# A change to a kernel

A Trainium2 kernel in Tile. Each change is traced through the code before it is run; then its result is given, and at the end why.

## The inputs

From the reference program:

~~~python
D_MODEL = 2048
BATCH = 1
SEQ = 1024
DEPTH = 1
ATTN_HEAD_DIM = 64
ATTN_WIDTH = D_MODEL // 2
ATTN_HEADS = ATTN_WIDTH // ATTN_HEAD_DIM
ATTN_KV_HEADS = ATTN_HEADS // 4
ATTN_GROUP = ATTN_HEADS // ATTN_KV_HEADS
ATTN_KV_COLS = ATTN_KV_HEADS * ATTN_HEAD_DIM
WINDOW = 128
BLOCK = 128
HALO = -(-WINDOW // BLOCK)
N_BUCKETS = 32
MAX_DISTANCE = 128
RET_WIDTH = D_MODEL - ATTN_WIDTH
RET_HEADS = 8
RET_VAL_DIM = RET_WIDTH // RET_HEADS
RET_KEY_DIM = RET_VAL_DIM // 2
RET_QK_COLS = RET_HEADS * RET_KEY_DIM
CHUNK = 128
ROPE_BASE = 10000.0
MIX_WIDTH = ATTN_WIDTH + RET_WIDTH
SPLIT_SIZES = (ATTN_WIDTH, ATTN_KV_COLS, ATTN_KV_COLS, ATTN_WIDTH,
               RET_QK_COLS, RET_QK_COLS, RET_WIDTH, RET_WIDTH)
IN_WIDTH = sum(SPLIT_SIZES)
EPS = 1e-6
kernel_name = 'hymba_swa_retention_block'
_drawn_inputs = setup_inputs
def setup_inputs(seed: int = 0) -> dict:
    key = jax.random.key(seed)
    ks = jax.random.split(key, 12)
    f32 = jnp.float32
    x = jax.random.normal(ks[0], (BATCH, SEQ, D_MODEL), f32)
    norm_w = 1.0 + 0.02 * jax.random.normal(ks[1], (DEPTH, D_MODEL), f32)
    w_in = jax.random.normal(ks[2], (DEPTH, D_MODEL, IN_WIDTH), f32) * D_MODEL ** -0.5
    attn_sink = 0.5 * jax.random.normal(ks[3], (DEPTH, ATTN_HEADS), f32)
    rel_bias = 0.1 * jax.random.normal(ks[4], (N_BUCKETS, ATTN_HEADS), f32)
    attn_out_norm_w = 1.0 + 0.02 * jax.random.normal(ks[5], (DEPTH, ATTN_WIDTH), f32)
    scales = jnp.log(2.0 ** (5.0 + jnp.arange(RET_HEADS, dtype=f32)) - 1.0)
    ret_decay_fwd = scales[None] + 0.05 * jax.random.normal(ks[6], (DEPTH, RET_HEADS), f32)
    ret_decay_bwd = scales[None] + 0.05 * jax.random.normal(ks[7], (DEPTH, RET_HEADS), f32)
    ret_gn_w = 1.0 + 0.02 * jax.random.normal(ks[8], (DEPTH, RET_WIDTH), f32)
    w_out = jax.random.normal(ks[9], (DEPTH, MIX_WIDTH, D_MODEL), f32) * MIX_WIDTH ** -0.5
    final_norm_w = 1.0 + 0.02 * jax.random.normal(ks[10], (D_MODEL,), f32)
    return {'x': x, 'norm_w': norm_w, 'w_in': w_in, 'attn_sink': attn_sink,
            'rel_bias': rel_bias, 'attn_out_norm_w': attn_out_norm_w,
            'ret_decay_fwd': ret_decay_fwd, 'ret_decay_bwd': ret_decay_bwd,
            'ret_gn_w': ret_gn_w, 'w_out': w_out, 'final_norm_w': final_norm_w}
def setup_inputs(seed=0):
    import zlib
    import numpy as np
    out = dict(_drawn_inputs(seed))
    spreads = {}
    factors = {'attn_sink': 8.0, 'attn_out_norm_w': 7.398, 'ret_gn_w': 8.0, 'final_norm_w': 2.863}
    for name, (base, spread) in spreads.items():
        noise = np.random.default_rng([zlib.crc32(name.encode()), seed]).standard_normal(out[name].shape)
        drawn = base * np.exp(spread * noise) if base else spread * noise
        out[name] = __import__('jax').numpy.asarray(drawn.astype(out[name].dtype))
    for name, factor in factors.items():
        out[name] = (out[name] * factor).astype(out[name].dtype)
    return out
~~~

## The kernel

This version passes the check below. Parts that the changes do not touch are left out, as marked.

~~~python
from collections import deque
from contextlib import ExitStack
import concourse.bass as bass
import concourse.tile as tile
from concourse import mybir
from concourse._compat import with_exitstack
from concourse.masks import make_identity
F32 = mybir.dt.float32
F32R = mybir.dt.float32r
AF = mybir.ActivationFunctionType
ALU = mybir.AluOpType
PSUM = bass.MemoryType.PSUM
DRAM = bass.MemoryType.DRAM
S, D, E = 1024, 2048, 5632
NK = D // 128
NT = S // 128
EPS = 1e-6
ATT, RET = 0, 1024
NT2 = 6
STD = [("ka", 0), ("va", 0), ("qa", 0), ("qa", 1), ("qa", 2), ("qa", 3)]
FAST = [("ga", 0), ("qk", 0), ("vr", 0), ("gr", 0), ("qk", 1), ("vr", 1), ("gr", 1), ("ga", 1)]
FAST += [("qk", 2), ("vr", 2), ("gr", 2), ("qk", 3), ("vr", 3), ("gr", 3), ("ga", 2), ("ga", 3)]
ROWS = [0, 1, 8, 9, 2, 3, 10, 11, 12, 13, 4, 5, 14, 15, 6, 7]
NS, NF = len(STD), len(FAST)
W_STD = 8 * NS
W_ALL = W_STD + 4 * NF
@with_exitstack
def hybrid_block(ctx: ExitStack, tc: tile.TileContext, a: dict, out: bass.AP):
    nc = tc.nc
    V, A, G, T, SP = nc.vector, nc.scalar, nc.gpsimd, nc.tensor, nc.sync
    dram = ctx.enter_context(tc.tile_pool(name="dram", bufs=1, space=DRAM))
    gd = dram.tile([2048, S], F32, name="gd")
    md = dram.tile([2048, S], F32, name="md")
    mpd = dram.tile([8, 128, 2, S], F32, name="mpd")
    kd = dram.tile([256, S], F32, name="kd")
    vd = dram.tile([4, 128, 8, 64], F32, name="vd")
    br = dram.tile([16, 512], F32, name="br")
    bd = dram.tile([16, 128, 512], F32, name="bd")
    dd = dram.tile([8, 128, 128], F32, name="dd")
    qdd = dram.tile([4, 128, 2, 128], F32, name="qdd")
    rbd = dram.tile([128, S], F32, name="rbd")
    qsd = dram.tile([8, 2, 128, S], F32, name="qsd")
    cd = dram.tile([28, 128, 512], F32, name="cd")
    xd = dram.tile([16, 128, 512], F32, name="xd")
    yd = dram.tile([NF, 4, 128, 512], F32, name="yd")
    rqk = dram.tile([4, 2, 128, S], F32, name="rqk")
    vrd = dram.tile([4, 128, 8, 256], F32, name="vrd")
    cp = ctx.enter_context(tc.tile_pool(name="const", bufs=1))
    hp = ctx.enter_context(tc.tile_pool(name="h", bufs=1))
    wp = ctx.enter_context(tc.tile_pool(name="w", bufs=1))
    com = ctx.enter_context(tc.tile_pool(name="com", bufs=1))
    ps = ctx.enter_context(tc.tile_pool(name="ps", bufs=1, space=PSUM))
    ph_ctx = ctx.enter_context(ExitStack())
    stp = ph_ctx.enter_context(tc.tile_pool(name="start", bufs=1))
    hT = hp.tile([128, 28, 1024], F32R, name="hT")
    ident = cp.tile([128, 128], F32, name="ident")
    nw = cp.tile([128, NK], F32, name="nw")
    ew = cp.tile([128, 16], F32, name="ew")
    nsink = cp.tile([128, 16], F32, name="nsink")
    sink = cp.tile([128, 16], F32, name="sink")
    kdec = cp.tile([128, 16], F32, name="kdec")
    cdec = cp.tile([128, 16], F32, name="cdec")
    rcol = cp.tile([128, 8], F32, name="rcol")
    mhalf = cp.tile([128, 8], F32, name="mhalf")
    ones = cp.tile([128, 2], F32, name="ones")
    cnt = [0]
    phase = [stp]
    def nm(p):
        cnt[0] += 1
        return f"{p}{cnt[0]}"
    pend, given, serial = deque(), {}, {}
    def out_of(pool, shape, dt, tag, bufs):
        n = given[tag] = given.get(tag, -1) + 1
        last = max((k for k, x in enumerate(pend) if x[2][0] == tag and x[2][1] <= n - bufs), default=-1)
        for _ in range(last + 1):
            pend.popleft()[1]()
        t = pool.tile(shape, dt, tag=tag, name=nm(tag + "_"), bufs=bufs)
        serial[t.name] = (tag, n)
        return t
    def store(dst, src, t, then=None, delay=7):
        def go():
            SP.dma_start(dst, src)
            if then is not None:
                then()
        pend.append((pt[0] + delay, go, serial[t.name]))
    def store_now(dst, src, then=None):
        A.dma_start(dst, src)
        if then is not None:
            then()
    def held(t, bufs):
        tag, n = serial[t.name]
        return t
    def flush(everything=False):
        while pend and (everything or pend[0][0] <= pt[0]):
            pend.popleft()[1]()
    def t2(dt=F32):
        return out_of(com, [128, 512], dt, "t2", NT2)
    def et_(tag):
        return out_of(com, [128, 512], F32, tag, 3 if tag == "e2" else 2)
    def rt(dt):
        return wp.tile([128, 512], dt, tag="r", name=nm("r"), bufs=8)
    def wpair(i):
        return w_high(), w_low()
    def w_high():
        return wp.tile([128, 512], F32R, tag="wh", name=nm("wh"), bufs=3)
    def w_low():
        return wp.tile([128, 512], F32R, tag="wl", name=nm("wl"), bufs=3)
    def small(k, tag, bufs=1):
        return phase[0].tile([128, k], F32, tag=tag, name=nm(tag), bufs=bufs)
    def psum(tag, bufs):
        return ps.tile([128, 512], F32, tag=tag, name=nm("ps" + tag), bufs=bufs)
    def pS():
        return psum("ST", 3)
    def pT():
        return psum("ST", 3)
    def pO():
        return psum("O", 1)
    def pM():
        return [psum("Ma", 2), psum("Ma", 2), psum("Mb", 2), psum("Mb", 2)]
    def tt(eng, o, x, y, op):
        eng.tensor_tensor(o, x, y, op)
    def stt(eng, o, x, s, y, op0, op1):
        eng.scalar_tensor_tensor(o, x, s, y, op0, op1)
    def split(o_hi, o_lo, x, eng=None):
        A.copy(o_hi, x)
        tt(eng or V, o_lo, x, o_hi.bitcast(F32), ALU.subtract)
    def rsqrt_small(v, k, tag, bufs=1):
        y = small(k, tag + "y", bufs)
        t = small(k, tag + "t", bufs)
        tt(G, y, v, mhalf[:, :k], ALU.pow)
        newton(t, v, y)
        return y, t
    def newton(t, v, y):
        tt(V, t, v, y, ALU.mult)
        tt(V, t, t, y, ALU.mult)
        V.tensor_scalar(t, t, -0.5, 1.5, ALU.mult, ALU.add)
# ... lines 137 to 152 left out
    def w_src(i):
        if i >= W_ALL:
            i -= W_ALL
            return a["w_out"][(16 * (i // 16) + ROWS[i % 16] if i < 64 else i) % 64]
        if i >= W_STD:
            return a["w_half"][i - W_STD]
        u, j = divmod(i, 8)
        return a["w_in"][8 * u + (j + 7) % 8 if u == NS - 1 else i]
    def w_load(i):
        if i < n_w[0] and i not in wraw and i not in wsp:
            if i < W_STD:
                r = et_("e11")
            elif i < W_ALL:
                r = rt(F32)
            else:
                r = et_(("e11", "e2", "e12", "e2", "e11", "e12", "e2")[(i - W_ALL) % 7])
            SP.dma_start(r, w_src(i))
            wraw[i] = r
    def w_split(i):
        if i < n_w[0] and i not in wsp:
            hi, lo = wpair(i)
            split(hi, lo, wraw.pop(i), G if i < W_ALL else V)
            wsp[i] = (hi, lo)
    jobs, aux, post = deque(), deque(), deque()
    step = [0]
    done = set()
    def pump(queue, n):
        while queue and n > 0:
            g, wait = queue[0]
            if wait is not None:
                if callable(wait):
                    if not wait():
                        return
                elif step[0] < wait:
                    return
            try:
# ... lines 189 to 226 left out
    def drain(queue, until):
        while until not in done:
            if not queue:
                flush(True)
                if until is None or until in done:
                    return
            g, _ = queue[0]
            try:
                queue[0] = (g, next(g))
            except StopIteration:
                queue.popleft()
    xraw, xrest = {}, {}
    def t4():
        return out_of(stp, [128, 1024], F32, "t4", 5)
    def x_load(k):
        if k < NK:
            xraw[k] = t4()
            if k:
                SP.dma_start(xraw[k], a["xT"][k])
            else:
                for z in range(2):
                    SP.dma_start(xraw[k][:, 512 * z : 512 * z + 512], a["xT"][k][:, 512 * z : 512 * z + 512])
    def hx(k, part, c0, c1):
        if k < 14:
            return hT[:, 2 * k + part, c0:c1]
        z = c0 // 512
        return xrest[k, part, z][:, c0 - 512 * z : c1 - 512 * z]
# ... lines 254 to 270 left out
    def setup():
        make_identity(nc, ident)
        SP.dma_start(ew, a["ew"])
        sb = a["attn_sink"]
        SP.dma_start(sink, bass.AP(tensor=sb.tensor, offset=sb.offset, ap=[[0, 128], [1, 16]]))
        G.memset(mhalf, -0.5)
        V.tensor_scalar(nsink, sink, -1.0, None, ALU.mult)
        yield
# ... lines 279 to 291 left out
    def bias_copies(g):
        yield ready("rows")
        for h in range(4 * g, 4 * g + 4):
            r = t2()
            b0 = br[h : h + 1, 0:512]
            SP.dma_start(r, bass.AP(tensor=b0.tensor, offset=b0.offset, ap=[[0, 128], [1, 512]]))
            yield
            yield
            store(bd[h], r, r, (lambda: done.add(("bias", g))) if h % 4 == 3 else None, 1)
            yield
    def sumsq():
        ssq = small(16, "ssq")
        tiles = {}
# ... lines 305 to 322 left out
        for _ in range(7):
# ... lines 324 to 329 left out
    def decay():
# ... lines 331 to 359 left out
        yield
        A.activation(cdec, lg[:, :16], AF.Exp, scale=128.0)
        V.tensor_scalar(kdec[:, 0:8], lg[:, 0:8], jc[:, 0:1], None, ALU.mult)
        V.tensor_scalar(kdec[:, 8:16], lg[:, 8:16], jc[:, 1:2], None, ALU.mult)
# ... lines 364 to 369 left out
        for h in range(8):
            t = t2()
            o = t[:, 0:128]
            V.tensor_scalar(o, ab[:, 0:128], lg[:, h : h + 1], None, ALU.mult)
            stt(V, o, ab[:, 128:256], lg[:, 8 + h : 9 + h], o, ALU.mult, ALU.add)
            A.activation(o, o, AF.Exp)
            V.tensor_scalar(o, o, 0.125, None, ALU.mult)
            store(dd[h], o, t)
            if h % 2:
                yield
        for p in range(4):
            t = t2()
            o = t[:, 0:256]
            A.activation(o[:, 0:128], ab[:, 256:384], AF.Exp, scale=lg[:, 16 + p : 17 + p])
            A.activation(o[:, 128:256], ab[:, 384:512], AF.Exp, scale=lg[:, 20 + p : 21 + p])
            store(qdd[p], o.rearrange("p (d i) -> p d i", d=2), t, (lambda: done.add("decay")) if p == 3 else None)
            if p % 2:
                yield
    def combine():
        loaded = {}
        def load(j):
            loaded[j] = [t4() for _ in range(2)]
            for y in range(2):
                SP.dma_start(loaded[j][y], a["xT"][4 * y + j])
# ... lines 394 to 408 left out
            def less(p, x, y):
                c = out_of(stp, [128, 512], F32, "crow", 8)
                tt(V, c, x, y, ALU.subtract)
                store(cd[4 * p + j], c, c)
                return c
# ... lines 414 to 423 left out
    def normalise_rest():
        loaded = {}
        for i in range(8 + 2):
# ... lines 427 to 430 left out
            if i >= 2:
                x = loaded.pop(i - 2)
                for z in range(2):
                    y = x[:, 512 * z : 512 * z + 512]
# ... lines 435 to 437 left out
    def k_post(tiles):
        while "rb" not in done:
            yield
        for b, t in enumerate(tiles):
            et, hf = b // 2, b % 2
            stt(V, t, t, 0.125, rb[hf], ALU.mult, ALU.mult)
            store(kd[128 * et : 128 * et + 128, 512 * hf : 512 * hf + 512], t, t)
            yield
    def q_post(i, tiles):
        for b, t in enumerate(tiles):
            et, hf = b // 2, b % 2
            for part in range(2):
                x = t2(F32R)
                if part == 0:
                    A.copy(x, t)
                    hi = x
                else:
                    tt(V, x, t, hi.bitcast(F32), ALU.subtract)
                last = (lambda: done.add(("qa", i))) if b == 3 and part else None
                store(qsd[2 * i + et, part, :, 512 * hf : 512 * hf + 512], x.bitcast(F32), x, last)
            yield
    acc = [None]
    def attn_job(g):
        att = phase[0]
        def k4(dt):
            return att.tile([128, 1024], dt, tag="k4", name=nm("k4_"), bufs=3)
        kh, kl, vs = k4(F32R), k4(F32R), k4(F32R)
        bias, qj, P, PT, st, dg = {}, {}, {}, {}, {}, {}
        def load_bias(h):
            bias[h] = att.tile([128, 384], F32, tag="bias", name=nm("bias"), bufs=3)
            b0 = bd[4 * g + h : 4 * g + h + 1, 0:1, 127:128]
            SP.dma_start(bias[h], bass.AP(tensor=b0.tensor, offset=b0.offset, ap=[[511, 128], [1, 384]]))
        def q_load(b2):
            pr, n = divmod(2 * b2, 8)
            q = att.tile([128, 2, 256], F32R, tag="qj", name=nm("qj"), bufs=2)
            for part in range(2):
                src = qsd[2 * g + pr, part, :, 128 * n : 128 * n + 256]
                SP.dma_start(q[64 * part : 64 * part + 64].bitcast(F32), src.rearrange("(c d) t -> d c t", c=2))
            qj[b2] = q
        load_bias(0)
        load_bias(1)
# ... lines 479 to 483 left out
        for _ in range(4):
            yield
        vr3 = vs3[:, :, 64:128].bitcast(F32)
        for hf in range(2):
            sl = slice(512 * hf, 512 * hf + 512)
            A.copy(kh[:, sl], kl[:, sl].bitcast(F32))
        A.copy(vs3[:, :, 0:64], vr3)
        yield
        for hf in range(2):
            sl = slice(512 * hf, 512 * hf + 512)
            tt(V, kl[:, sl], kl[:, sl].bitcast(F32), kh[:, sl].bitcast(F32), ALU.subtract)
        tt(V, vs3[:, :, 64:128], vr3, vs3[:, :, 0:64].bitcast(F32), ALU.subtract)
        def divide(j):
            b, c = divmod(j, 2)
            d = att.tile([128, 128], F32, tag="dg", name=nm("dg"), bufs=3)
            sums = st[b][1]
            if c == 0:
                V.reciprocal(sums, sums)
            else:
                st.pop(b)
            V.tensor_scalar(d, ident, sums[:, c : c + 1], None, ALU.mult)
            dg[j] = d
        yield
        for t in range(32 + 8):
            if t >= 6 and t % 2 == 0 and (t - 6) // 2 < 16:
                b = (t - 6) // 2
                pr, n = divmod(b, 8)
                m0, m1 = max(n - 1, 0), min(n + 2, 8)
                hi, lo = PT.pop(b)
                o = pO()
                for i in range(m1 - m0):
                    T.matmul(o[:, :256], vs3[:, m0 + i, :], hi[:, i, :, :], start=(i == 0), stop=False)
                    T.matmul(o[:, :256], vs3[:, m0 + i, :], lo[:, i, :, :], start=False, stop=(i == m1 - m0 - 1))
                u = out_of(att, [128, 2, 128], F32, "u", 2)
                A.copy(u.rearrange("p h q -> p (h q)"), o[:, :256])
                last = (lambda: done.add(("attn", g))) if b == 15 else None
                store_now(mpd[2 * g + pr, :, :, 128 * n : 128 * n + 128], u, last)
            if t >= 4 and t - 4 < 32:
                j = t - 4
                b, c = divmod(j, 2)
                pr, n = divmod(b, 8)
                nk = min(n + 2, 8) - max(n - 1, 0)
                x, d = P.pop(j), dg.pop(j)
                p = pT()
                for i in range(nk):
                    c0 = slice(128 * i, 128 * i + 128)
                    T.matmul(p[:, c0], x[:, c0], d, start=(i == 0), stop=True, skip_group_check=True)
                if c == 0:
                    PT[b] = tuple(
                        att.tile([128, 3, 2, 128], F32R, tag=w, name=nm(w), bufs=1) for w in ("PTh", "PTl")
                    )
                hi, lo = PT[b]
                p3 = p.rearrange("p (k q) -> p k q", q=128)[:, :nk, :]
                A.copy(hi[:, :nk, c, :], p3)
                tt(V, lo[:, :nk, c, :], p3, hi[:, :nk, c, :].bitcast(F32), ALU.subtract)
            if t < 32:
                b, c = divmod(t, 2)
                pr, n = divmod(b, 8)
                head = 4 * g + 2 * pr + c
                m0, m1 = max(n - 1, 0), min(n + 2, 8)
                W, k0 = 128 * (m1 - m0), 128 * (m0 - n + 1)
                q = qj[b // 2][:, c, 128 * (n % 2) : 128 * (n % 2) + 128]
                p = pS()
                T.matmul(p[:, :W], q, kh[:, 128 * m0 : 128 * m1], start=True, stop=False)
                T.matmul(p[:, :W], q, kl[:, 128 * m0 : 128 * m1], start=False, stop=True)
                if c == 0:
                    st[b] = tuple(small(2, w, 4) for w in ("nmx", "sums"))
                nmx, sums = st[b]
                x = att.tile([128, 388], F32, tag="P", name=nm("P"), bufs=4)
                V.tensor_copy(x[:, W : W + 1], nsink[:, head : head + 1])
                P[t] = x
                V.tensor_tensor_reduce(
                    x[:, :W], p[:, :W], bias[2 * pr + c][:, k0 : k0 + W], -1.0, nsink[:, head : head + 1],
                    ALU.add, ALU.min, nmx[:, c : c + 1],
                )
                A.activation(
                    x[:, : W + 1], x[:, : W + 1], AF.Exp, bias=nmx[:, c : c + 1], scale=-1.0, accum_out=sums[:, c : c + 1]
                )
                if t in (4, 16):
                    load_bias(2 if t == 4 else 3)
                if t % 4 == 1 and t + 3 < 32:
                    q_load(t // 4 + 1)
            if t >= 2 and t - 2 < 32:
                divide(t - 2)
            yield
    def attn_sum(g):
        for _ in range(3):
            yield
        for kk in (2 * g, 2 * g + 1):
            for hf in range(2):
                sl = slice(512 * hf, 512 * hf + 512)
                x, y = t2(), t2()
                for part, z in ((0, x), (1, y)):
                    SP.dma_start(z, mpd[kk, 64 * part : 64 * part + 64, :, sl].rearrange("d h t -> (d h) t"))
                for _ in range(5):
                    yield
                tt(V, x, x, y, ALU.add)
                last = (lambda: done.add(("sum", g))) if kk % 2 and hf else None
                store(md[128 * kk : 128 * kk + 128, sl], x, x, last)
                if kk:
                    A.activation(y, x, AF.Square)
                    tt(G, acc[0][:, sl], acc[0][:, sl], y, ALU.add)
                else:
                    A.activation(acc[0][:, sl], x, AF.Square)
                yield
    def attn_norm():
        v = small(8, "anv")
        p = pS()
        for t in range(8):
            T.matmul(
                p[:, 2 * t : 2 * t + 2], acc[0][:, 128 * t : 128 * t + 128], ones,
                start=(t == 0), stop=True, skip_group_check=True,
            )
        V.tensor_scalar(v, p[:, 0:16].rearrange("p (t z) -> p t z", z=2)[:, :, 0], 1.0 / 1024, EPS, ALU.mult, ALU.add)
        y, t = rsqrt_small(v, 8, "an")
        tt(V, y, y, t, ALU.mult)
        for _ in range(5):
            yield
        rA = phase[0].tile([128, 1024], F32, tag="k4", name="rA", bufs=3)
        col_to_rows(y, [rA[:, 0:512], rA[:, 512:1024]])
        SP.dma_start(rbd, rA)
        done.add("attn_norm")
        yield
    def ret_job(p):
        rp = phase[0]
        def r4(tag):
            return rp.tile([128, 1024], F32, tag=tag, name=nm(tag), bufs=1)
        rq, rk = r4("rq"), r4("rk")
        vt = rp.tile([128, 8, 256], F32, tag="vt", name=nm("vt"))
        SP.dma_start(rk, rqk[p, 1])
        SP.dma_start(rq, rqk[p, 0])
        SP.dma_start(vt, vrd[p])
        dt = rp.tile([128, 2, 128], F32, tag="dt", name=nm("dt"))
        SP.dma_start(dt, dd[2 * p : 2 * p + 2].rearrange("h j i -> j h i"))
        qd = rp.tile([128, 2, 128], F32, tag="qd", name=nm("qd"))
        SP.dma_start(qd, qdd[p])
        yield
        yield
        kT, SD, ST, QS, O = {}, {}, {}, {}, {}
        kcol = kdec.rearrange("p (d h) -> p h d", d=2)[:, 2 * p : 2 * p + 2, :]
        def k_tr(h):
            q = pT()
            for c in range(4):
                T.transpose(q[:, 128 * c : 128 * c + 128], rk[:, 512 * h + 128 * c : 512 * h + 128 * c + 128], ident)
            kT[h] = r4("kT")
            dst = kT[h].rearrange("p (c a d x) -> p c a d x", c=4, a=2, d=2)
            src = q.rearrange("p (c a x) -> p c a x", c=4, a=2)
            for ah in range(2):
                for d in range(2):
                    A.activation(dst[:, :, ah, d, :], src[:, :, ah, :], AF.Copy, scale=kcol[:, ah, d : d + 1])
        def s_t(ah, h):
            q = pS()
            for c in range(4):
                sl = slice(512 * h + 128 * c, 512 * h + 128 * c + 128)
                T.matmul(
                    q[:, 128 * c : 128 * c + 128], rk[64 * ah : 64 * ah + 64, sl], rq[64 * ah : 64 * ah + 64, sl],
                    start=(c == 0), stop=True, skip_group_check=True,
                )
            sd = rp.tile([128, 4, 128], F32, tag="sd", name=nm("sd"), bufs=2)
            tt(V, sd, q.rearrange("p (c i) -> p c i", c=4), dt[:, ah : ah + 1, :].to_broadcast([128, 4, 128]), ALU.mult)
            SD[ah, h] = sd
        def vsl(c8, ah):
            return vt[:, c8, 128 * ah : 128 * ah + 128]
        def kv(ah, h):
            q = pS()
            k4 = kT[h].rearrange("p (c a x) -> p c a x", c=4, a=2)
            for c in range(4):
                T.matmul(
                    q[:, 128 * c : 128 * c + 128], k4[:, c, ah, :], vsl(4 * h + c, ah),
                    start=(c == 0), stop=True, skip_group_check=True,
                )
            if h == 0:
                ST[ah] = r4(f"ST{ah}")
                G.memset(ST[ah][0:64, 0:128], 0.0)
                G.memset(ST[ah][64:128, 896:1024], 0.0)
# ... lines 659 to 674 left out
        def q_dec(ah, h):
            x = rp.tile([128, 512], F32, tag="qs", name=nm("qs"))
            src = rq[64 * ah : 64 * ah + 64, 512 * h : 512 * h + 512].rearrange("p (c i) -> p c i", c=4)
            for d in range(2):
                tt(G if d else V, x[64 * d : 64 * d + 64, :].rearrange("p (c i) -> p c i", c=4), src,
                   qd[64 * ah : 64 * ah + 64, d : d + 1, :].to_broadcast([64, 4, 128]), ALU.mult)
            QS[ah, h] = x
        def o_mm(ah, h, part):
# ... lines 683 to 685 left out
            for c in (0, 1) if part == 0 else (2, 3):
                n = 4 * h + c
                T.matmul(o[:, 128 * c : 128 * c + 128], SD[ah, h][:, c, :], vsl(n, ah),
                         start=(c == 0), stop=False, skip_group_check=True)
                T.matmul(o[:, 128 * c : 128 * c + 128], QS[ah, h][:, 128 * c : 128 * c + 128],
                         ST[ah][:, 128 * n : 128 * n + 128], start=False, stop=True, skip_group_check=True)
            if part == 1:
                stats = small(24, "bst", 2)
                mv = small(8, "bmv", 2)
                on = rp.tile([128, 4, 128], F32, tag="on", name=nm("on"), bufs=2)
# ... lines 696 to 705 left out
        def o_fin(ah, h):
            on, mv2, v, y = O[ah, h]
            t = small(4, "bnt", 2)
            newton(t, v, y)
            tt(V, y, y, t, ALU.mult)
            stt(V, t, mv2[:, :, 0], -1.0, y, ALU.mult, ALU.mult)
            O[ah, h] = (on, t, y)
        def o_norm(ah, h):
            on, t, y = O[ah, h]
            for c in range(4):
                A.activation(on[:, c, :], on[:, c, :], AF.Identity, bias=t[:, c : c + 1], scale=y[:, c : c + 1])
            assert ("gr", p) in done
            e0 = RET + 128 * (2 * p + ah)
            so = t2()
            SP.dma_start(so, gd[e0 : e0 + 128, 512 * h : 512 * h + 512])
            O[ah, h] = (on, so)
        def o_tr(ah, h):
            on, so = O.pop((ah, h))
            q = pT()
            for c in range(4):
                T.transpose(q[:, 128 * c : 128 * c + 128], on[:, c, :], ident)
            e0 = RET + 128 * (2 * p + ah)
            tt(V, so, q, so, ALU.mult)
            last = (lambda: done.add(("ret", p))) if (ah, h) == (1, 1) else None
            store(md[e0 : e0 + 128, 512 * h : 512 * h + 512], so, so, last)
        for todo in (
# ... lines 732 to 742 left out
            ((o_mm, 0, 0, 1),),
            ((s_t, 1, 0), (q_dec, 0, 1)),
            (),
            ((o_fin, 0, 0),),
            ((o_norm, 0, 0), (o_mm, 0, 1, 0)),
            ((o_mm, 0, 1, 1),),
            ((q_dec, 1, 0), (s_t, 1, 1)),
            ((o_tr, 0, 0),),
            ((o_fin, 0, 1),),
            ((o_norm, 0, 1), (o_mm, 1, 0, 0)),
            ((o_mm, 1, 0, 1),),
            ((q_dec, 1, 1),),
            ((o_tr, 0, 1),),
            ((o_fin, 1, 0),),
            ((o_norm, 1, 0), (o_mm, 1, 1, 0)),
            ((o_mm, 1, 1, 1),),
            (),
            ((o_tr, 1, 0),),
            ((o_fin, 1, 1),),
            ((o_norm, 1, 1),),
            (),
            (),
            ((o_tr, 1, 1),),
        ):
            for f, *args in todo:
                f(*args)
            yield
    omix = {}
    def orow(kk, hf, part):
        sl = slice(512 * part, 512 * part + 512)
        if hf == 0:
            n = ROWS.index(kk)
            return hT[:, 16 + n if n < 12 else n - 12, sl]
        return hT[:, 4 + kk, sl] if kk < 12 else omix[kk][part]
    def mixed_row(kk, hf):
        sl = slice(512 * hf, 512 * hf + 512)
        r = t2()
        SP.dma_start(r, md[128 * kk : 128 * kk + 128, sl])
        if kk < 8:
            g, n = t2(), t2()
            SP.dma_start(g, gd[128 * kk : 128 * kk + 128, sl])
            SP.dma_start(n, rbd[:, sl])
            for _ in range(5):
                yield
            tt(G, g, g, n, ALU.mult)
            tt(G, r, r, g, ALU.mult)
            yield
            yield
        for _ in range(3):
            yield
        if hf and kk >= 12:
            omix[kk] = (rt(F32R), rt(F32R))
        c = ew[:, kk : kk + 1]
        A.activation(orow(kk, hf, 0), r, AF.Copy, scale=c)
        yield
        yield
        stt(V, orow(kk, hf, 1), r, c, orow(kk, hf, 0).bitcast(F32), ALU.mult, ALU.subtract)
        done.add(("mix", kk, hf))
        yield
    def evac(u, b, p, st):
        kind, i = STD[u]
        hf = b % 2
        d = t2()
        if kind == "va":
            for z in range(2):
                c = rcol[:, 2 * b + z : 2 * b + z + 1]
                dz, pz = d[:, 256 * z : 256 * z + 256], p[:, 256 * z : 256 * z + 256]
                if b % 2 == 0:
                    V.tensor_scalar(dz, pz, c, None, ALU.mult)
                else:
                    A.activation(dz, pz, AF.Copy, scale=c)
            for z in range(2):
                store(
                    vd[:, :, 2 * b + z, :].rearrange("g p d -> p g d"),
                    d[:, 256 * z : 256 * z + 256].rearrange("p (g d) -> p g d", g=4), d,
                )
        elif kind == "ka":
            (V.tensor_copy if b % 2 else A.copy)(d, p)
        else:
            tt(V, d, p, rb[hf], ALU.mult)
        st.append(d)
    staged = {}
    def c_load(ph, r):
        staged[r] = t2()
        SP.dma_start(staged[r], xd[r] if ph else cd[r])
    def c_split(r):
        x = held(staged.pop(r), NT2)
        hi = hT[:, r, 0:512]
        A.copy(hi, x)
        return lambda: tt(V, hT[:, r, 512:1024], x, hi.bitcast(F32), ALU.subtract)
    SP.dma_start(nw, a["nw"])
    w_load(0)
# ... lines 835 to 852 left out
    def ready(*names):
        return lambda: all(n in done for n in names)
    def attention(g):
        if g == 1:
            pace[0] = 2.6
        yield ready(("qa", g), ("bias", g), "att")
        yield from attn_job(g)
    def after(gen, *names):
        yield ready(*names)
        assert all(n in done for n in names), names
        yield from gen
    for g in range(4):
        jobs.append((attention(g), None))
    jobs.append((after(attn_norm(), ("sum", 3)), None))
    raws, sums, ready_w, banks, outs = {}, {}, {}, {}, {}
    def raw_room(q, which):
        if q < NF:
            for x in which:
                raws[q, x] = rt(F32)
    def raw_load(q, x):
        if q < NF:
            SP.dma_start(raws[q, x], a["w_fast"][q, x])
    def prep_sums(q, part):
        if not 0 <= q < NF:
            return
        eng = G
        if part == 0:
            sums[q] = rt(F32)
            tt(eng, raws[q, 0], raws[q, 0], raws[q, 2], ALU.subtract)
            tt(eng, sums[q], raws[q, 3], raws[q, 0], ALU.subtract)
        elif part == 1:
            tt(eng, raws[q, 2], raws[q, 2], raws[q, 3], ALU.add)
        else:
            tt(eng, sums[q], raws[q, 1], sums[q], ALU.subtract)
    def prep(q, p):
        src = {0: 0, 1: 1, 3: 2, 4: 0, 5: 3}.get(p)
        src = sums[q] if src is None else raws[q, src]
        hi, lo = wpair(q)
        split(hi, lo, src, G)
        ready_w[q, p] = (hi, lo)
    def multiply(q, p, between):
        if p in (0, 1, 3):
            banks[q, "abc"[(0, 1, 3).index(p)]] = psum("Ma" if p == 0 else "Mb", 2)
        bank = banks[q, {0: "a", 2: "a", 4: "a", 5: "a", 1: "b", 3: "c", 6: "c"}[p]]
        wh, wl = ready_w.pop((q, p))
        for j in range(4):
            ws = slice(128 * j, 128 * j + 128)
            hh, hl = hT[:, 4 * p + j, 0:512], hT[:, 4 * p + j, 512:1024]
            T.matmul(bank, wh[:, ws], hh, start=(j == 0 and p in (0, 1, 3)), stop=False, skip_group_check=True)
            T.matmul(bank, wh[:, ws], hl, start=False, stop=False, skip_group_check=True)
            T.matmul(bank, wl[:, ws], hh, start=False, stop=(j == 3), skip_group_check=True)
            if j == 1:
                between()
            point()
    later, slot = deque(), [0]
    def lag(n, f):
        later.append((slot[0] + n, f))
    def run_later(everything=False):
        for _ in range(len(later)):
            at, f = later.popleft()
            if everything or at <= slot[0]:
                f()
            else:
                later.append((at, f))
    def quarter(b):
        return et_(("e11", "e12", "e2", "e2")[b])
    def partial(q, b):
        if (q, b) not in outs:
            outs[q, b] = quarter(b)
        return outs[q, b]
    def collect(q, p):
        ba, bb, bc = (banks.get((q, c)) for c in "abc")
        def take(b, bank):
            A.copy(partial(q, b), bank)
        def more(b, bank):
            tt(V, outs[q, b], bank, outs[q, b], ALU.add)
            deliver(q, b)
# ... lines 930 to 944 left out
    def deliver(q, b):
        t = outs.pop((q, b))
        if b == 2:
            store_now(yd[q, b], t)
        else:
            store(yd[q, b], t, t, None, 12)
    slots = []
# ... lines 952 to 955 left out
    LAST = NF - 1
# ... lines 957 to 966 left out
        for _ in range(6):
# ... lines 968 to 970 left out
        for hf in range(2):
# ... lines 972 to 1001 left out
    for u, (kind, i) in enumerate(STD):
# ... lines 1003 to 1005 left out
        st = []
        last_u = u == NS - 1
        for pos in range(NK):
# ... lines 1009 to 1017 left out
            if last_u and pos == 0:
# ... lines 1019 to 1021 left out
                phase[0] = ph_ctx.enter_context(tc.tile_pool(name="att", bufs=1, reuse_waits="tile"))
                acc[0] = phase[0].tile([128, 1024], F32, tag="acc", name="acc")
# ... lines 1024 to 1029 left out
            if last_u and pos == 2:
                rowq.append((rows_in(), None))
            if last_u and pos == 7:
                raw_room(0, (2, 0, 3, 1))
                for x in (0, 2, 3, 1):
                    raw_load(0, x)
            elif last_u and pos == 13:
                prep_sums(0, 0)
                prep_sums(0, 1)
            elif last_u and pos in (12, 14):
                prep(*slots[pos // 2 - 6])
            wh, wl = wsp[wi]
            first, last = pos == 0, pos == NK - 1
            for b in range(4):
                p = plain[b]
                if kind == "va":
                    for z in range(2):
# ... lines 1047 to 1049 left out
                        po = p[:, 256 * z : 256 * z + 256]
                        T.matmul(po, hh, wh[:, ws], start=first and z == 0, stop=False, skip_group_check=True)
                        T.matmul(po, hh, wl[:, ws], start=False, stop=False, skip_group_check=True)
                        T.matmul(po, hl, wh[:, ws], start=False, stop=last, skip_group_check=True)
                else:
                    et, hf = b // 2, b % 2
                    ws = slice(256 * kk + 128 * et, 256 * kk + 128 * et + 128)
                    hh, hl = hx(k, 0, 512 * hf, 512 * hf + 512), hx(k, 1, 512 * hf, 512 * hf + 512)
                    T.matmul(p, wh[:, ws], hh, start=first, stop=False)
                    T.matmul(p, wh[:, ws], hl, start=False, stop=False)
                    T.matmul(p, wl[:, ws], hh, start=False, stop=last)
                if last:
                    if u >= 1:
                        drain(aux, "rb")
                    evac(u, b, p, st)
                point()
            if kk == 1:
                del wsp[wi]
        if kind == "ka":
            post.append((k_post(st), None))
        elif kind == "qa":
            post.append((q_post(i, st), None))
    def retention(p):
        yield ready(("qk", p), ("vr", p), "ret")
        yield from ret_job(p)
    step[0] = 16 * NS
    old, coming = deque(), deque()
    for n, (q, p) in enumerate(slots):
        slot[0] = n
        if p == 0 and q:
            prep_sums(q, 0)
        elif p == 6:
            prep_sums(q + 1, 1)
        elif p == (3 if q == LAST else 4):
            prep_sums(q, 2)
        if p == 2:
# ... lines 1086 to 1088 left out
            if q == 0:
                raw_load(1, 2)
        elif p == 5:
            raw_load(q + 2, 2)
        elif p == 3:
            raw_room(q + 1, (1,))
            raw_load(q + 1, 1)
        def between():
            if n + 2 < len(slots):
                prep(*slots[n + 2])
            run_later()
        if not q:
            for r in range(4 * p, 4 * p + 4):
                drain(rowq, ("row", r))
        multiply(q, p, between)
        collect(q, p)
        for _ in range(2):
            if old and old[0][0] <= n:
                lag(1, c_split(old.popleft()[1]))
            if coming:
                r = coming.popleft()
                c_load(1, r)
                old.append((n + 1, r))
        if q == NF - 1 and p < 4:
            coming.extend(4 * p + j for j in range(4))
        if (q, p) == (LAST, 4):
            n_w[0] = W_ALL
            w_load(W_STD)
            w_load(W_STD + 1)
        elif (q, p) == (LAST, 6):
            w_split(W_STD)
    run_later(True)
    while old or coming:
        if old:
            c_split(old.popleft()[1])()
        if coming:
            r = coming.popleft()
            c_load(1, r)
            old.append((0, r))
    def mixer():
        for hf in range(2):
            order = ROWS if hf == 0 else range(16)
            for n in range(0, 16, 2):
                pair = order[n : n + 2]
                need = ("ga", pair[0] // 2) if pair[0] < 8 else ("ret", (pair[0] - 8) // 2)
                yield ready(need)
                drain(post if pair[0] < 8 else jobs, need)
                two = [mixed_row(kk, hf) for kk in pair]
                if hf == 0 and n >= 10:
                    for _ in zip(*two):
                        yield
                    for g in two:
                        yield from g
                else:
                    for g in two:
                        yield from g
    for u, (kind, i) in enumerate(FAST):
        if u == 2:
            drain(jobs, ("attn", 3))
            drain(aux, ("sum", 3))
            drain(jobs, "attn_norm")
            flush(True)
            ph_ctx.close()
            phase[0] = ph_ctx.enter_context(tc.tile_pool(name="ret", bufs=1, reuse_waits="tile"))
            done.add("ret")
            pace[0], apace[0] = 2.9, 2.2
            for g in range(4):
                jobs.append((retention(g), None))
# ... lines 1157 to 1160 left out
        tiles = []
        for w in range(4):
# ... lines 1163 to 1166 left out
            w_load(wi + 2)
            wh, wl = wsp.pop(wi)
            for b in range(4):
                et, hf = b // 2, b % 2
# ... lines 1171 to 1187 left out
        if kind in ("ga", "gr"):
            post.append((gate_post(kind, i, tiles), None))
        elif kind == "qk":
            post.append((rope_post(i, tiles), None))
        else:
            post.append((value_post(i, tiles), None))
    apace[0] = 1.1
    def wrow(k, part):
        return hT[:, 16 + k if k < 12 else k - 12, 512 * part : 512 * part + 512]
    base = 16 * NS + 8 * NF
    outp = None
    for hf in range(2):
        ys = []
        for cb in range(4):
# ... lines 1202 to 1205 left out
            for k in range(NK):
# ... lines 1207 to 1213 left out
                if un == 0:
                    drain(aux, ("mix", kk, 0))
                elif un == 4:
                    drain(aux, ("mix", kk, 1))
                if un == 0 and k == 14:
                    ph_ctx.close()
                    outp = phase[0] = ph_ctx.enter_context(tc.tile_pool(name="outp", bufs=1, reuse_waits="tile"))
                    fw = outp.tile([128, D], F32, name="fw")
                    s_ = a["final_norm_w"]
                    SP.dma_start(fw, bass.AP(tensor=s_.tensor, offset=s_.offset, ap=[[0, 128], [1, D]]))
                wh, wl = wsp.pop(wi)
                mhs, mls = orow(kk, hf, 0), orow(kk, hf, 1)
                for b in range(4):
# ... lines 1227 to 1231 left out
                    if k == NK - 1:
                        evac_out(nc, a, outp, ys, hf, cb, b, p, nm, t2)
                    point()
                if un >= 4 and un <= 6:
                    i0 = 16 * (un - 4) + k
                    if i0 % 3 == 0 and i0 // 3 < 16:
                        kk = i0 // 3
                        r = t2()
                        SP.dma_start(r, a["w_out"][48 + kk])
                        split(wrow(kk, 0), wrow(kk, 1), r, G)
# ... lines 1242 to 1259 left out
def evac_out(nc, a, outp, ys, hf, cb, b, p, nm, t2):
    if cb == 0:
        y = outp.tile([128, D], F32, tag="y", name=nm("y"), bufs=4)
        q = outp.tile([128, 4], F32, tag="yq", name=nm("yq"), bufs=8)
        ys.append((y, q))
    y, q = ys[b]
    r = t2()
    tok = 512 * hf + 128 * b
    sl = slice(512 * cb, 512 * cb + 512)
    nc.sync.dma_start(r, a["x"][tok : tok + 128, sl])
    nc.vector.tensor_tensor(y[:, sl], p, r, ALU.add)
    nc.scalar.activation(r, y[:, sl], AF.Square, accum_out=q[:, cb : cb + 1])
def finish_out(nc, ys, which, fw, out, hf, rsqrt_small, small):
    V = nc.vector
# ... lines 1274 to 1286 left out
def finish_last(nc, a, outp, yq, p, fw, out, rsqrt_small, small, nm, t2):
    V, A = nc.vector, nc.scalar
# ... lines 1289 to 1296 left out
        sl = slice(512 * cb, 512 * cb + 512)
# ... lines 1298 to 1300 left out
        sl, c = slice(1536 + 256 * z, 1792 + 256 * z), slice(256 * z, 256 * z + 256)
        V.tensor_tensor(y[:, sl], p[:, c], r[:, c], ALU.add)
        nc.scalar.activation(r[:, c], y[:, sl], AF.Square, accum_out=h[:, z : z + 1])
    sl = slice(1536, 2048)
# ... lines 1305 to 1310 left out
        sl = slice(512 * cb, 512 * cb + 512)
# ... lines 1312 to 1319 left out
    first = np.array([12, 16, 23, 32, 46, 64, 91])
# ... lines 1321 to 1351 left out
    qa, ka, va, ga, qr, kr, vr, gr = 0, 1024, 1280, 1536, 2560, 3072, 3584, 4608
    def columns(kind, n):
        if kind == "qk":
            return np.concatenate([w[:, qr + 128 * n : qr + 128 * n + 128], w[:, kr + 128 * n : kr + 128 * n + 128]], axis=1)
        c0 = {"qa": qa, "ka": ka, "va": va, "ga": ga, "vr": vr, "gr": gr}[kind] + 256 * n
        c = w[:, c0 : c0 + 256]
        return c[:, paired(256)] if kind == "ga" else c
    def paired(n):
        return np.arange(n).reshape(-1, 2, 64).transpose(0, 2, 1).reshape(-1)
# ... lines 1361 to 1385 left out
def kernel(**inputs):
# ... lines 1387 to 1391 left out
    for name, v in _layout(inputs).items():
        v = np.ascontiguousarray(v)
        arrays["in_" + name] = v
        args[name] = nc.dram_tensor("in_" + name, v.shape, mybir.dt.from_np(v.dtype), kind="ExternalInput").ap()
    out = nc.dram_tensor("out_0", (S, D), F32, kind="ExternalOutput").ap()
# ... lines 1397 to 1401 left out
~~~

## The check

Each version is built for the chip and then run in the instruction-level simulator with its race detector on. The run must end, and the outputs must be finite and agree with the reference within bounds. A version can fail by a data race, a semaphore race, a deadlock, NaN or inf, wrong values, a read of memory that it has not written, or a refusal by the build. The simulator fills memory that was never written with NaN and refuses most reads of bytes that still belong to an earlier tile. Tile gives a tile its slot at its first write; tiles of one tag take their slots in the order in which the code first writes them, while other ready work may be reordered; a deadlock over slots is found when the kernel is built. The race detector takes semaphore waits and drains, with what follows from them, as order. Queue order serves between TensorE's matmuls and transposes, except in the row-tile case below; on another engine it does not order a compute instruction's write after an earlier compute instruction's read, whatever the distance. It also counts as data races, when nothing orders them, two engines on one PSUM bank and 32-partition quadrant, reads included; two matmuls from different row tiles of one tiling mode into one bank and quadrant; and two Pool instructions in which different Q7 cores both read or both write the same 16 partitions, the cores being counted from each operand's start partition. A wait on an engine's compute instruction covers its earlier compute instructions. Most reads of SBUF or PSUM bytes last written under another tensor's name are refused, padding included.

## Change 1, to the kernel above

~~~diff
--- before.py
+++ after.py
@@ -17,6 +17,7 @@
 EPS = 1e-6
 ATT, RET = 0, 1024
 NT2 = 6
+LAGS = (8, 5, 3)
 STD = [("ka", 0), ("va", 0), ("qa", 0), ("qa", 1), ("qa", 2), ("qa", 3)]
 FAST = [("ga", 0), ("qk", 0), ("vr", 0), ("gr", 0), ("qk", 1), ("vr", 1), ("gr", 1), ("ga", 1)]
 FAST += [("qk", 2), ("vr", 2), ("gr", 2), ("qk", 3), ("vr", 3), ("gr", 3), ("ga", 2), ("ga", 3)]
@@ -462,7 +463,7 @@
         def k4(dt):
             return att.tile([128, 1024], dt, tag="k4", name=nm("k4_"), bufs=3)
         kh, kl, vs = k4(F32R), k4(F32R), k4(F32R)
-        bias, qj, P, PT, st, dg = {}, {}, {}, {}, {}, {}
+        bias, qj, P, PT, st = {}, {}, {}, {}, {}
         def load_bias(h):
             bias[h] = att.tile([128, 384], F32, tag="bias", name=nm("bias"), bufs=3)
             b0 = bd[4 * g + h : 4 * g + h + 1, 0:1, 127:128]
@@ -493,16 +494,14 @@
             sl = slice(512 * hf, 512 * hf + 512)
             tt(V, kl[:, sl], kl[:, sl].bitcast(F32), kh[:, sl].bitcast(F32), ALU.subtract)
         tt(V, vs3[:, :, 64:128], vr3, vs3[:, :, 0:64].bitcast(F32), ALU.subtract)
-        def divide(j):
-            b, c = divmod(j, 2)
-            d = att.tile([128, 128], F32, tag="dg", name=nm("dg"), bufs=3)
-            sums = st[b][1]
-            if c == 0:
-                V.reciprocal(sums, sums)
-            else:
-                st.pop(b)
-            V.tensor_scalar(d, ident, sums[:, c : c + 1], None, ALU.mult)
-            dg[j] = d
+        def normalise(b):
+            n = b % 8
+            W = 128 * (min(n + 2, 8) - max(n - 1, 0))
+            sums = st.pop(b)[1]
+            V.reciprocal(sums, sums)
+            x, y = P[2 * b], P[2 * b + 1]
+            V.tensor_scalar(x[:, :W], x[:, :W], sums[:, 0:1], None, ALU.mult)
+            A.activation(y[:, :W], y[:, :W], AF.Copy, scale=sums[:, 1:2])
         yield
         for t in range(32 + 8):
             if t >= 6 and t % 2 == 0 and (t - 6) // 2 < 16:
@@ -523,11 +522,11 @@
                 b, c = divmod(j, 2)
                 pr, n = divmod(b, 8)
                 nk = min(n + 2, 8) - max(n - 1, 0)
-                x, d = P.pop(j), dg.pop(j)
+                x = P.pop(j)
                 p = pT()
                 for i in range(nk):
                     c0 = slice(128 * i, 128 * i + 128)
-                    T.matmul(p[:, c0], x[:, c0], d, start=(i == 0), stop=True, skip_group_check=True)
+                    T.transpose(p[:, c0], x[:, c0], ident)
                 if c == 0:
                     PT[b] = tuple(
                         att.tile([128, 3, 2, 128], F32R, tag=w, name=nm(w), bufs=1) for w in ("PTh", "PTl")
@@ -559,12 +558,14 @@
                 A.activation(
                     x[:, : W + 1], x[:, : W + 1], AF.Exp, bias=nmx[:, c : c + 1], scale=-1.0, accum_out=sums[:, c : c + 1]
                 )
+                if c == 0 and b:
+                    normalise(b - 1)
                 if t in (4, 16):
                     load_bias(2 if t == 4 else 3)
                 if t % 4 == 1 and t + 3 < 32:
                     q_load(t // 4 + 1)
-            if t >= 2 and t - 2 < 32:
-                divide(t - 2)
+            if t == 32:
+                normalise(15)
             yield
     def attn_sum(g):
         for _ in range(3):
@@ -604,21 +605,35 @@
         SP.dma_start(rbd, rA)
         done.add("attn_norm")
         yield
+    fetched = {}
     def ret_job(p):
         rp = phase[0]
         def r4(tag):
             return rp.tile([128, 1024], F32, tag=tag, name=nm(tag), bufs=1)
-        rq, rk = r4("rq"), r4("rk")
-        vt = rp.tile([128, 8, 256], F32, tag="vt", name=nm("vt"))
-        SP.dma_start(rk, rqk[p, 1])
-        SP.dma_start(rq, rqk[p, 0])
-        SP.dma_start(vt, vrd[p])
-        dt = rp.tile([128, 2, 128], F32, tag="dt", name=nm("dt"))
-        SP.dma_start(dt, dd[2 * p : 2 * p + 2].rearrange("h j i -> j h i"))
-        qd = rp.tile([128, 2, 128], F32, tag="qd", name=nm("qd"))
-        SP.dma_start(qd, qdd[p])
-        yield
-        yield
+        def fetch(p, which):
+            t = fetched.setdefault(p, {})
+            if which in t:
+                return
+            if which == "rk":
+                t["rk"], t["rq"] = r4("rk"), r4("rq")
+                SP.dma_start(t["rk"], rqk[p, 1])
+                SP.dma_start(t["rq"], rqk[p, 0])
+                t["dt"] = rp.tile([128, 2, 128], F32, tag="dt", name=nm("dt"))
+                SP.dma_start(t["dt"], dd[2 * p : 2 * p + 2].rearrange("h j i -> j h i"))
+                t["qd"] = rp.tile([128, 2, 128], F32, tag="qd", name=nm("qd"))
+                SP.dma_start(t["qd"], qdd[p])
+            else:
+                t["vt"] = rp.tile([128, 8, 256], F32, tag="vt", name=nm("vt"))
+                SP.dma_start(t["vt"], vrd[p])
+        if "vt" not in fetched.get(p, {}):
+            fetch(p, "rk")
+            fetch(p, "vt")
+            for _ in range(4):
+                yield
+        rk, rq, dt, qd, vt = (fetched[p][x] for x in ("rk", "rq", "dt", "qd", "vt"))
+        def ahead(which):
+            if p < 3 and ("qk", p + 1) in done and (which == "rk" or ("vr", p + 1) in done):
+                fetch(p + 1, which)
         kT, SD, ST, QS, O = {}, {}, {}, {}, {}
         kcol = kdec.rearrange("p (d h) -> p h d", d=2)[:, 2 * p : 2 * p + 2, :]
         def k_tr(h):
@@ -752,11 +767,11 @@
             ((o_norm, 0, 1), (o_mm, 1, 0, 0)),
             ((o_mm, 1, 0, 1),),
             ((q_dec, 1, 1),),
-            ((o_tr, 0, 1),),
+            ((o_tr, 0, 1), (ahead, "rk")),
             ((o_fin, 1, 0),),
             ((o_norm, 1, 0), (o_mm, 1, 1, 0)),
             ((o_mm, 1, 1, 1),),
-            (),
+            ((ahead, "vt"),),
             ((o_tr, 1, 0),),
             ((o_fin, 1, 1),),
             ((o_norm, 1, 1),),
@@ -774,30 +789,49 @@
             n = ROWS.index(kk)
             return hT[:, 16 + n if n < 12 else n - 12, sl]
         return hT[:, 4 + kk, sl] if kk < 12 else omix[kk][part]
-    def mixed_row(kk, hf):
+    def mixed_row(kk, hf, buf):
         sl = slice(512 * hf, 512 * hf + 512)
-        r = t2()
+        if kk < 8:
+            g, n = buf(), buf()
+            SP.dma_start(g, gd[128 * kk : 128 * kk + 128, sl])
+            SP.dma_start(n, rbd[:, sl])
+        r = buf()
         SP.dma_start(r, md[128 * kk : 128 * kk + 128, sl])
         if kk < 8:
-            g, n = t2(), t2()
-            SP.dma_start(g, gd[128 * kk : 128 * kk + 128, sl])
-            SP.dma_start(n, rbd[:, sl])
-            for _ in range(5):
+            for _ in range(LAGS[0]):
                 yield
             tt(G, g, g, n, ALU.mult)
             tt(G, r, r, g, ALU.mult)
-            yield
-            yield
-        for _ in range(3):
+        for _ in range(LAGS[1]):
             yield
         if hf and kk >= 12:
             omix[kk] = (rt(F32R), rt(F32R))
         c = ew[:, kk : kk + 1]
         A.activation(orow(kk, hf, 0), r, AF.Copy, scale=c)
-        yield
-        yield
+        for _ in range(LAGS[2]):
+            yield
         stt(V, orow(kk, hf, 1), r, c, orow(kk, hf, 0).bitcast(F32), ALU.mult, ALU.subtract)
         done.add(("mix", kk, hf))
+    def mixed_pair(pair, hf, kept):
+        ring = lambda: rt(F32)
+        if pair[0] >= 8:
+            bufs = t2, t2
+        elif hf or kept:
+            bufs = ring, t2
+        else:
+            bufs = ring, ring
+        first, second = (mixed_row(kk, hf, x) for kk, x in zip(pair, bufs))
+        if not hf and not kept and pair[0] < 8:
+            yield from first
+            yield
+        for _ in range(3):
+            if next(first, 0) is None:
+                yield
+        while True:
+            x, y = next(first, 0), next(second, 0)
+            if x == y == 0:
+                break
+            yield
         yield
     def evac(u, b, p, st):
         kind, i = STD[u]
@@ -1133,15 +1167,7 @@
                 need = ("ga", pair[0] // 2) if pair[0] < 8 else ("ret", (pair[0] - 8) // 2)
                 yield ready(need)
                 drain(post if pair[0] < 8 else jobs, need)
-                two = [mixed_row(kk, hf) for kk in pair]
-                if hf == 0 and n >= 10:
-                    for _ in zip(*two):
-                        yield
-                    for g in two:
-                        yield from g
-                else:
-                    for g in two:
-                        yield from g
+                yield from mixed_pair(pair, hf, n >= 10)
     for u, (kind, i) in enumerate(FAST):
         if u == 2:
             drain(jobs, ("attn", 3))
~~~

### Trace

1. Hunks in order.
 - `LAGS = (8, 5, 3)` is added.
 - attn_job: `dg` and `divide` go. `normalise(b)` scales the two `P` tiles (bufs=4) in place from `sums`. `T.transpose` replaces the matmul into a `pT()` bank (tag "ST").
 - ret_job: loads of tags rk, rq, dt, qd, vt (one slot each) move into `fetch`, kept in the outer dict `fetched`. `ahead` calls are put in two schedule steps.
 - mixed_row takes `buf`. `mixed_pair` picks `rt(F32)` (tag "r", 8 slots) or `t2` (6 slots) and interleaves two rows.
 - mixer calls `mixed_pair`.

2. Attention, first trips.
 - t=0 and t=1 write P[0], P[1] and both columns of `sums` for b=0.
 - t=2 has c=0, b=1, so `normalise(0)` runs. Both `accum_out` columns are written, and P[0], P[1] are still in the dict.
 - At t=4 the block above pops j=0, then P[4] is allocated as the fifth tile of tag "P". Its predecessor P[0] has had its last reader, the transposes, emitted just before. `normalise(1)` then touches P[2], P[3].

3. Middle and last trips.
 - t=16 gives `normalise(7)`: n=7, W=128*(8-6)=256, the same W that t=14 and 15 used.
 - t=18 gives `normalise(8)`: n=0, W=256. A middle n gives 384.
 - t=30 gives `normalise(14)`. t=32 is outside `if t < 32` and calls `normalise(15)` on P[30], P[31], which are popped at t=34 and 35.
 - All 16 blocks are scaled exactly once, two trips before their transposes. `st.pop(b)` matches the one creation per b, and four slots of `sums` cover two live pairs.

4. Is the arithmetic the same? Old: x.T @ diag(1/sum), giving entry [k, q] = x[q, k]/sum[q]. New: x[q, :] times 1/sum[q], then a transpose, giving the same entry. `sums` includes the sink column because the exponential runs over W+1, and `reciprocal` follows both accumulations. Column W stays unscaled but no transpose reads it, as nk*128 = W.

5. Are the operands legal? `x`, `ident` and the PSUM slice are all F32 128x128. The page on PSUM says fp32 transposes write the input dtype, so output and input agree. Several transposes share one bank, but each slice is written once and nothing accumulates, so a transpose clearing written-bits loses no data; `k_tr` uses the same form with tag "ST". ScalarE Copy with a [128,1] scale and in-place SBUF output is an ordinary activation. Same-engine dependences (reciprocal, then `tensor_scalar` reading `sums`) get semaphores from Tile.

6. ret_job, slots of one buffer. Does `ahead("rk")` overwrite live rk, rq, dt or qd? Their readers are `k_tr`, `s_t` and `q_dec`. The last `s_t` is (1,1), and the last `q_dec` is (1,1), one step before `(ahead, "rk")`. The printed remainder has only o_tr, o_fin, o_norm and o_mm, the last reading SD, QS, ST and vt. Thirteen lines of o_mm are left out. For vt, `o_mm(1,1,1)` is the step before `(ahead, "vt")`, and `kv` would stand in the left-out head of the schedule. New tiles are stored under p+1 while the closures of p keep their own names, so no stale handle is used.

7. Is the DRAM source written? `ahead` demands ("qk", p+1), and for vt also ("vr", p+1). Retention waited on those same marks before. rope_post and value_post are partly left out, so their marks are taken as they were.

8. Partial fetch.
 - rk fetched and vt not: the next job sees no "vt", `fetch(p,"rk")` returns at once, and vt loads. Sound.
 - Reverse: ("qk",p+1) missing at the first `ahead`, yet both marks present at the second. Then "vt" is in the dict, the guard skips, and `fetched[p]["rk"]` raises KeyError. That needs qk and vr to complete within four job steps.
 - FAST places vr a whole unit after qk. `pace[0]` is 2.9, so if that is points per job step, four steps are about 12 points. A unit is at least 4 w by 4 b, 16 or more points if each b calls `point()` (left out). Both posts go through one queue in order. The event looks improbable, but the left-out `point` and post bodies prevent a full close.

9. Does starting sooner break `assert ("gr", p) in done`? The old path spent 2 yields after the marks. The new unfetched path spends 4. The fetched path had vr done at the `ahead("vt")` step, with seven yields before job p ends. Both are at least as late after vr as before.

10. mixed_pair control flow.
 - A live generator's `next` gives None, an exhausted one 0, so `x == y == 0` holds only when both are finished.
 - Ring/ring case (hf 0, pairs 0,1 and 2,3): first runs out completely, three `next(first, 0)` return 0 without a yield, then second runs.
 - Other cases: first leads by three steps.
 - The trailing context `yield` now belongs to mixed_pair. Every row reaches `done.add(("mix", kk, hf))`.

11. Can tag "r" deadlock? FAST raws take it through `w_load`, and a mixed row takes three. Each raw is freed by its own split, and each mixed tile by multiplies and copies that depend only on loads and on hT readers already emitted. None needs a later "r" tile. `omix` takes all eight slots for kk 12 to 15 at hf=1. That comes after rows 0 to 7 of hf=1 and after ("ga", 3), the last FAST unit, beyond which `w_load` uses `et_` tags. No ring request follows, so this holds.

12. "t2" demand: the old pair could hold six; now at most three for the second row, or one each for kk>=8. Pressure falls. Ring tiles are never passed to `store`, so the missing `serial` entry is harmless.

13. Could a mixed row overwrite hT rows 0 to 3 while FAST still reads them? Only n>=12 writes there. Pair n=10 starts at ("ga", 2) as before, but now takes about 20 yields against 13 or 14, and pair (14,15) first writes after 5 yields instead of 3. The writes move later, not earlier. hf=1 writes rows 4 to 15 only after ("ga", 3). `drain(aux, ("mix", kk, 0))` still forces each row before its consumer.

14. `rbd` and `md` for kk<8: `drain(jobs, "attn_norm")` and `flush(True)` at u==2 precede the rows if the mixer is queued after them (lines left out, untouched). Reordering g, n ahead of r changes no source.

15. Weighing: no certain fault appears. The riskiest new access is the prefetch into single-slot rk/rq/vt, closed by `((q_dec, 1, 1),)` and `((o_mm, 1, 1, 1),)` standing before the `ahead` steps. The residue is the KeyError of step 8, which would be a build failure. The forecast is that the version should pass.

Verdict before the run: it passes the check (chance of passing: 85 in 100).

### Result

The version passed the check.

## Why change 1 passed

A near version deadlocked:

~~~text
DeadlockException: Deadlock detected!
Tile r2575_12839 (needed by I-12856, InstTensorScalarPtr from kernel.py::124) is waiting for a slot of tag 'r' of pool 'w' (bufs=8); all of that tag's slots are held by r2543_12718, r2544_12719, r2552_12756, r2553_12757, r2565_12802, r2569_12819, r2570_12820, r2574_12838.
Tile t2_2757_13809 (needed by I-13810, InstDMACopy from kernel.py::1285) is waiting for a slot of tag 't2' of pool 'com' (bufs=6); all of that tag's slots are held by t2_2687_13457, t2_2690_13466, t2_2693_13475, t2_2696_13484, t2_2755_13795, t2_2756_13802.
[cut]
~~~

From that version to this one:

~~~diff
--- before.py
+++ after.py
@@ -792,10 +792,11 @@
     def mixed_row(kk, hf, buf):
         sl = slice(512 * hf, 512 * hf + 512)
-        r = buf()
-        SP.dma_start(r, md[128 * kk : 128 * kk + 128, sl])
         if kk < 8:
             g, n = buf(), buf()
             SP.dma_start(g, gd[128 * kk : 128 * kk + 128, sl])
             SP.dma_start(n, rbd[:, sl])
+        r = buf()
+        SP.dma_start(r, md[128 * kk : 128 * kk + 128, sl])
+        if kk < 8:
             for _ in range(LAGS[0]):
                 yield
@@ -812,7 +813,16 @@
         stt(V, orow(kk, hf, 1), r, c, orow(kk, hf, 0).bitcast(F32), ALU.mult, ALU.subtract)
         done.add(("mix", kk, hf))
-    def mixed_pair(pair, hf):
-        first = mixed_row(pair[0], hf, t2)
-        second = mixed_row(pair[1], hf, lambda: rt(F32))
+    def mixed_pair(pair, hf, kept):
+        ring = lambda: rt(F32)
+        if pair[0] >= 8:
+            bufs = t2, t2
+        elif hf or kept:
+            bufs = ring, t2
+        else:
+            bufs = ring, ring
+        first, second = (mixed_row(kk, hf, x) for kk, x in zip(pair, bufs))
+        if not hf and not kept and pair[0] < 8:
+            yield from first
+            yield
         for _ in range(3):
             if next(first, 0) is None:
@@ -1158,5 +1168,5 @@
                 yield ready(need)
                 drain(post if pair[0] < 8 else jobs, need)
-                yield from mixed_pair(pair, hf)
+                yield from mixed_pair(pair, hf, n >= 10)
     for u, (kind, i) in enumerate(FAST):
         if u == 2:
~~~

The tightest place is tag `r`, with 8 slots, in the last rows of hf=1. There `omix[kk] = (rt(F32R), rt(F32R))` for kk 12 to 15 takes all 8, and they stay held until the output matmuls read them. The load tile that the last of their writers reads must therefore come from elsewhere. `if pair[0] >= 8:` with `bufs = t2, t2` does that.

The near version gave every second row `lambda: rt(F32)`. The holders in its message fit this. r2543/r2544, r2552/r2553 and r2569/r2570 look like three `omix` pairs, r2574 the first half of the fourth, and r2565 very likely the loaded row 15. The missing r2575 would be first written by `stt(V, orow(kk, hf, 1), r, c, ...)`, which also reads r2565. So r2565 frees only after the instruction that waits for a slot: nine tiles for eight slots. The waiting t2 tile is likely a consequence, since output work needs the mixed rows.

In the passing version both rows of such a pair load through `t2`. The ring loads of rows 0 to 7 are read before their rows end. The rule that a deadlock over slots is found at build comes from the statement of the check.

On a chip. No chip run of this version is shown, and a pass in the simulator leaves that open.

The trace in hindsight. The forecast was right. Step 11 decided it: it counts `omix` at all eight slots and says "No ring request follows". It never quotes `if pair[0] >= 8:`, the line that makes this true; step 12 only implies it with "one each for kk>=8". Step 15 ranks the retention prefetch as the riskiest access, while the near version broke on the ring.

The recounts hold: 20 yields for pair n=10, 4 job steps between the two `ahead` calls, W=256 at t=16.

The pass settles that the KeyError of step 8 does not occur with this pacing. Steps 6, 7, 8 and 14 leaned on left-out lines; step 8 also guessed at `point`.

To carry over. When load tiles move to a ring that also holds long-lived results, count at the tightest row all the results plus the load tile that the last result's writer still reads, and compare that with `bufs`.
